# A change to a kernel

A Trainium2 kernel in raw Bass for eight cores. Each change is traced through the code before it is run; then its result is given, and at the end why.

## The inputs

From the reference program:

~~~python
D_MODEL = 1024
BATCH = 8
SEQ = 2048
DEPTH = 4
DEC_BATCH = 128
DEC_SEQ = 1
PAST_LEN = 16384
W_A = D_MODEL
W_B = D_MODEL
W_C = 2 * D_MODEL
POOL_WINDOWS = (2, 4, 8, 16)
POOL_GROUPS = 4
POOL_GW = W_A // POOL_GROUPS
POOL_CTX = 15
SGU_GROUPS = 4
SGU_GW = W_B // SGU_GROUPS
CHUNK = 128
CONV_WIDTH = 3
CONV_CTX = CONV_WIDTH - 1
N_MEM = 256
XA_HEADS = 4
XA_HD = D_MODEL // XA_HEADS
EPS = 1e-6
def setup_inputs(seed: int = 0) -> dict:
    key = jax.random.key(seed)
    ks = jax.random.split(key, 26)
    n_even = (DEPTH + 1) // 2
    n_odd = DEPTH // 2
    def nrm(k, shape, scale=1.0):
        return jax.random.normal(k, shape, jnp.float32) * scale
    return {
        "x_prompt": nrm(ks[0], (BATCH, SEQ, D_MODEL)),
        "x_sample": nrm(ks[1], (DEC_BATCH, DEC_SEQ, D_MODEL)),
        "mem_prompt": nrm(ks[2], (BATCH, N_MEM, D_MODEL)),
        "state_pool": nrm(ks[3], (n_even, DEC_BATCH, POOL_CTX, W_A)),
        "state_conv": nrm(ks[4], (n_odd, DEC_BATCH, CONV_CTX, W_C)),
        "cache_mem_k": nrm(ks[5], (DEPTH, DEC_BATCH, N_MEM, XA_HEADS, XA_HD)),
        "cache_mem_v": nrm(ks[6], (DEPTH, DEC_BATCH, N_MEM, XA_HEADS, XA_HD)),
        "norm_mix_g": 1.0 + nrm(ks[7], (DEPTH, D_MODEL), 0.05),
        "norm_xattn_g": 1.0 + nrm(ks[8], (DEPTH, D_MODEL), 0.05),
        "norm_mem_g": 1.0 + nrm(ks[9], (DEPTH, D_MODEL), 0.05),
        "w_in_ab": nrm(ks[10], (n_even, D_MODEL, 2 * W_A + 3 * W_B), D_MODEL ** -0.5),
        "pool_maps": nrm(ks[11], (n_even, POOL_GROUPS, POOL_GW, POOL_GW), POOL_GW ** -0.5),
        "pool_scale": 0.5 + nrm(ks[12], (n_even, W_A), 0.05),
        "sgu_w": nrm(ks[13], (n_even, SGU_GROUPS, CHUNK, CHUNK), CHUNK ** -0.5),
        "sgu_b": 1.0 + nrm(ks[14], (n_even, SGU_GROUPS, CHUNK), 0.1),
        "sgu_g": 1.0 + nrm(ks[15], (n_even, W_B), 0.05),
        "w_out_ab": nrm(ks[16], (n_even, W_A + W_B, D_MODEL), (W_A + W_B) ** -0.5),
        "w_in_c": nrm(ks[17], (n_odd, D_MODEL, 4 * W_C), D_MODEL ** -0.5),
        "conv_w": nrm(ks[18], (n_odd, CONV_WIDTH, W_C), CONV_WIDTH ** -0.5),
        "w_out_c": nrm(ks[19], (n_odd, W_C, D_MODEL), W_C ** -0.5),
        "w_q": nrm(ks[20], (DEPTH, D_MODEL, D_MODEL), D_MODEL ** -0.5),
        "w_k": nrm(ks[21], (DEPTH, D_MODEL, D_MODEL), D_MODEL ** -0.5),
        "w_v": nrm(ks[22], (DEPTH, D_MODEL, D_MODEL), D_MODEL ** -0.5),
        "w_o": nrm(ks[23], (DEPTH, D_MODEL, D_MODEL), D_MODEL ** -0.5),
        "norm_final_g": 1.0 + nrm(ks[24], (D_MODEL,), 0.05),
    }
~~~

## The kernel

This version passes the check below. Parts that the changes do not touch are left out, as marked.

~~~python
from contextlib import ExitStack
import numpy as np
import concourse.bass as bass
import concourse.mybir as mybir
from concourse.bass_utils import run_bass_kernel_spmd
F32 = mybir.dt.float32
BF16 = mybir.dt.bfloat16
I32 = mybir.dt.int32
AF = mybir.ActivationFunctionType
ALU = mybir.AluOpType
AX = mybir.AxisListType
NCORES = 8
D = 1024
SEQ = 2048
NS = 16
NT = SEQ + NS
DEPTH = 4
EPS = 1e-6
BLK = [(0, 512), (512, 512), (1024, 512), (1536, 512), (2048, NS)]
MBLK = [(0, 416), (416, 416), (832, 416), (1248, 416), (1664, 400)]
# ... lines 21 to 27 left out
    def inc(self, *key):
        self.count += self.step
        self.now[key] = self.count
        return self.sem, self.step
    def at(self, *key):
        return self.sem, (1 if self.known is None else self.known[key])
# ... lines 34 to 39 left out
        return self
def weight_order():
    cols = lambda name, i, r0, c0: (name, i, r0, 8, c0, 256)
# ... lines 43 to 61 stand in the diff
                yield cols("w_out_ab", j, D, q * 256)
        else:
            for half in range(2):
                for q in range(4):
                    for part in (2, 4, 0, 6):
                        yield cols("w_in_c", j, 0, part * D + half * D + q * 256)
                    if half == 0:
                        yield cols("w_k", i, 0, q * 256)
                        yield cols("w_v", i, 0, q * 256)
                for q in range(4):
                    yield cols("w_out_c", j, half * D, q * 256)
        for name in ("w_q", "w_o"):
            for q in range(4):
                yield cols(name, i, 0, q * 256)
W_ORDER = list(weight_order())
def build_program():
    nc = bass.Bass("TRN2", target_bir_lowering=False)
    def din(name, shape):
        return nc.dram_tensor(name, list(shape), F32, kind="ExternalInput").ap()
    def dout(name, shape):
        return nc.dram_tensor(name, list(shape), F32, kind="ExternalOutput").ap()
    xt_d = din("xt", [128, 8, NT]); memt_d = din("memt", [128, 8, 256])
    spool_d = din("spool", [2, NS, 15, D]); spoolt_d = din("spoolt", [2, 128, 8, NS * 15])
# ... lines 85 to 95 left out
    with ExitStack() as st:
# ... lines 97 to 105 left out
        DV = tally("dve_done")
# ... lines 107 to 116 left out
        BL = tally("sgu_b_load", 16)
        PL = tally("state_load", 16)
# ... lines 119 to 124 left out
        YA = sb("YA", [128, 8, NT], BF16)
        WB = sb("WB", [128, NW, 2048], BF16)
        TT = sb("TT", [128, 3, 2080], F32)
        TB = sb("TB", [128, 2, NT], BF16)
# ... lines 129 to 155 left out
        VST = sb("VST", [128, 2], F32)
        EPSC = sb("EPSC", [128, 1], F32)
# ... lines 158 to 165 stand in the diff
        WST = YAf[:, 3072:4096].rearrange("p (j g t) -> p j g t", j=2, g=4)
        SPT = T2[:, 0:1920].rearrange("p (c s r) -> p c s r", c=8, s=NS)
# ... lines 168 to 174 stand in the diff
        def pool_order():
            return [6, 7, 4, 5, 2, 3, 0, 1]
        def keys(n):
            return KV[n % NKV].rearrange("p (c m) -> p c m", c=8)
# ... lines 179 to 188 stand in the diff
        def two(x):
            return x.rearrange("p (a b) -> p a b", a=2)
# ... lines 191 to 200 left out
            return {12: range(0, 4), 13: range(4, 6), 14: range(6, 9), 15: range(9, 11), 17: (11,), 18: (12,),
                    20: (13,), 21: (14,), 23: (15,)}.get(u, ())
# ... lines 203 to 209 stand in the diff
                if b in held:
                    pe.wait_ge(*held[b][0].at(*held[b][1]))
                held[b] = (t, key)
            def acc(t, *key):
                b = ring["b"] % ring["n"]
                if b == ring["kept"]:
                    b = (b + 1) % ring["n"]
                ring["b"] = (b + 1) % ring["n"]
                own(b, t, *key)
                return b
            def weights(*src):
                n = wn["n"]
                wn["n"] += 1
                assert W_ORDER[n] == src
                a, c = src[3], src[5]
                pe.wait_ge(*WL[n % NW].at(n))
# ... lines 226 to 243 stand in the diff
                t0, m = BLK[bi]
                if b is None:
# ... lines 246 to 249 left out
                pe.wait_ge(*AC.at("sq", nn, bi))
                for kc in range(8):
# ... lines 252 to 291 stand in the diff
                pe.wait_ge(*AC.at("msq"))
                for kc in range(8):
                    ins = pe.matmul(PSA[:, b, 0:256], lhsT=onesb[:], rhs=MSQ[:, kc, :], start=(kc == 0), stop=(kc == 7))
# ... lines 295 to 300 stand in the diff
                for jj in range(2):
                    b = acc(AC, "kv", i, q * 4 + jj)
                    GRP["kv", i, q * 4 + jj] = b
                    for kc in range(8):
                        ins = pe.matmul(PSA[:, b, 0:256], lhsT=wv[:, kc, jj * 128:(jj + 1) * 128], rhs=MN[:, kc, :],
                                        start=(kc == 0), stop=(kc == 7))
                    ins.then_inc(*MM.inc("kv", i, q * 4 + jj))
                WUSE[n] = ("kv", i, q * 4 + 1)
                n, wv = wcols(("w_v", i), 0, 8, q * 256, 256)
                for a in range(2):
                    b = acc(AC, "kv", i, q * 4 + 2 + a)
                    GRP["kv", i, q * 4 + 2 + a] = b
                    for kc in range(8):
                        ins = pe.matmul(PSA[:, b, 0:256], lhsT=MN[:, kc, a * 128:(a + 1) * 128], rhs=wv[:, kc, :],
                                        start=(kc == 0), stop=(kc == 7))
                    ins.then_inc(*MM.inc("kv", i, q * 4 + 2 + a))
                WUSE[n] = ("kv", i, q * 4 + 3)
            def even_layer(i):
                j = i // 2
                wab = ("w_in_ab", j)
                def grouped(g):
                    pm = weights("pool_maps", 4 * j + g, 0, 2, 0, 256)
                    pe.wait_ge(*DV.at("pooled", j, g * 2 + 1))
                    for jj in range(2):
                        proj(pm, jj * 128, 2, TB, DV, ("ya", j, g * 2 + jj), table=MBLK)
                nn = 2 * i
                for k, cc in enumerate(pool_order()):
                    g, c0 = cc // 2, cc % 2 * 128
                    if k == 0:
# ... lines 330 to 332 left out
                        wga = wcols(wab, 0, 8, D + g * 256, 256)
                        for bi in range(5):
                            if i == 0 and bi < 4:
                                sums(0, bi + 1)
                            proj(wx, c0, 8, H, AC, ("xa", j, cc), [bi], nn, MBLK)
                            if i and bi < 2:
                                sums(nn, 3 + bi)
                            proj(wga, c0, 8, H, AC, ("ga", j, cc), [bi], None, MBLK)
# ... lines 341 to 343 left out
                    proj(wx, c0, 8, H, AC, ("xa", j, cc), table=MBLK)
                    if k % 2 == 0:
                        grouped(g + 1)
                        wga = wcols(wab, 0, 8, D + g * 256, 256)
# ... lines 348 to 355 stand in the diff
                    for b in vb:
                        own(b, DV, *(("nsv", j) if ti == 16 else ("vn", j, ti)))
                    for q in range(4):
                        for kc in range(8):
                            ins = pe.matmul(PSA[0:m, vb[q // 2], (q % 2) * 256:(q % 2) * 256 + 256],
                                            lhsT=H[:, kc, t0:t0 + m], rhs=wvs[q][1][:, kc, :],
                                            start=(kc == 0), stop=(kc == 7))
                    ins.then_inc(*MM.inc("v", j, ti))
                    for q in range(4):
                        WUSE[wvs[q][0]] = ("v", j, ti)
                def mix_tile(ti):
                    t0, m, par, vb, mb = e1_cfg(ti)
                    vn = TB[0:m, par, 0:1024]
                    if ti == 0:
                        pe.wait_ge(*PO.at("wt"))
                    if ti == 16:
                        own(mb[0], DV, "mixs", j, 7)
# ... lines 373 to 377 left out
                    else:
# ... lines 379 to 381 left out
                        for cc in range(8):
                            ins = pe.matmul(PSA[:, mb[cc // 4], (cc % 4) * 128:(cc % 4) * 128 + 128],
                                            lhsT=vn[:, cc * 128:(cc + 1) * 128], rhs=WT[:, j, cc // 2, :],
# ... lines 385 to 403 stand in the diff
                for half in range(2):
                    for pr in range(4):
                        c0 = half * D + pr * 256
                        for jj in range(2):
                            fc = half * 8 + pr * 2 + jj
                            if fc == 0:
                                wcg = wcols(wc, 0, 8, 2 * D + c0, 256)
                                proj(wcg, 0, 8, H, AC, ("cg", j, 0), [0], 2 * i, MBLK)
                                sums(2 * i, 3)
                                proj(wcg, 0, 8, H, AC, ("cg", j, 0), [1], 2 * i, MBLK)
                                sums(2 * i, 4)
                                proj(wcg, 0, 8, H, AC, ("cg", j, 0), [2], 2 * i, MBLK)
                                wxc = wcols(wc, 0, 8, 4 * D + c0, 256)
                                proj(wxc, 0, 8, H, DV, ("xc", j, 0), range(3), table=MBLK)
                                proj(wcg, 0, 8, H, AC, ("cg", j, 0), [3, 4], 2 * i, MBLK)
                                proj(wxc, 0, 8, H, DV, ("xc", j, 0), [3, 4], table=MBLK)
                            else:
                                wcg = wcg if jj else wcols(wc, 0, 8, 2 * D + c0, 256)
                                proj(wcg, jj * 128, 8, H, AC, ("cg", j, fc), table=MBLK)
                                wxc = wxc if jj else wcols(wc, 0, 8, 4 * D + c0, 256)
                                proj(wxc, jj * 128, 8, H, DV, ("xc", j, fc), table=MBLK)
                            wbg = wbg if jj else wcols(wc, 0, 8, c0, 256)
                            proj(wbg, jj * 128, 8, H, DV, ("bg", j, fc), table=MBLK)
                            wgg = wgg if jj else wcols(wc, 0, 8, 6 * D + c0, 256)
                            proj(wgg, jj * 128, 8, H, AC, ("gg", j, fc), table=MBLK)
# ... lines 429 to 436 stand in the diff
                wq = [wcols(("w_q", i), 0, 8, 0, 256)]
                wo = []
                def queries(dc, bi):
                    proj(wq[dc // 2], (dc % 2) * 128, 8, H, AC, ("q", i, dc), [bi], nn if dc == 0 else None)
                def scores(u):
                    h, bi = unit(u)
                    t0 = BLK[bi][0]
                    pe.wait_ge(*AC.at("q", i, 2 * h + 1, bi))
                    for tp in range(2):
                        b = acc(AC, "ex", i, u, 2 * tp + 1)
                        GRP["s", i, u, tp] = b
                        for k in range(2):
                            t = t0 + tp * 256 + k * 128
                            for dcc in range(2):
                                ins = pe.matmul(PSA[:, b, k * 256:(k + 1) * 256], lhsT=YA[:, 2 * h + dcc, t:t + 128],
# ... lines 452 to 518 left out
                for u in range(16):
# ... lines 520 to 529 left out
                    else:
                        bi, f0 = (u - 12) // 2, u % 2 * 4
                        pe.wait_ge(*DV.at("o", i, 9 + 2 * bi, 1))
                        for fc in range(f0, f0 + 4):
                            if bi == 0 and fc % 2 == 0:
                                wo.append(wcols(("w_o", i), 0, 8, fc * 128, 256))
                            out_group((i, 2), nxt, bi, fc, wo[fc // 2], None)
# ... lines 537 to 542 left out
                    elif u == 11:
# ... lines 544 to 554 left out
                pe.wait_ge(*DV.at("o", i, 13, 1))
                for fc in range(8):
# ... lines 557 to 570 stand in the diff
            def final():
                sums(8, 3)
# ... lines 573 to 581 left out
        def scalar_engine(act):
            def rstd(nn, bi):
# ... lines 584 to 587 left out
                act.activation(out=rs, in_=PSA[:, GRP["ss", nn, bi], 0:n], func=AF.Ln, bias=EPSC[:, 0:1],
                               scale=1.0 / D).then_inc(*AC.inc("ln", nn, bi))
                act.wait_ge(*AC.at("ln", nn, bi))
                act.activation(out=rs, in_=rs, func=AF.Exp, scale=-0.5).then_inc(*AC.inc("rs", nn, bi))
            def square(nn, bi, fc):
                t0, n = BLK[bi]
# ... lines 594 to 597 left out
            def out_group(name, nn, bi, fc):
                act.wait_ge(*DV.at("x", *name, fc, bi))
                square(nn, bi, fc)
                if fc == 1 and bi:
                    rstd(nn, bi - 1)
            def out_last(name, nn):
                act.wait_ge(*DV.at("xs", *name))
# ... lines 605 to 608 left out
            def out_blocks(name, nn):
                for bi in range(4):
                    for fc in range(8):
                        out_group(name, nn, bi, fc)
                out_last(name, nn)
            def memory_sums():
# ... lines 615 to 617 left out
                act.activation(out=RSM[:], in_=PSA[:, GRP["mss"], 0:256], func=AF.Ln, bias=EPSC[:, 0:1],
                               scale=1.0 / D).then_inc(*AC.inc("mln"))
                act.wait_ge(*AC.at("mln"))
                act.activation(out=RSM[:], in_=RSM[:], func=AF.Exp, scale=-0.5).then_inc(*AC.inc("mrs"))
            def memory_kv(i, q):
                for k in range(4):
                    n = q * 4 + k
                    b = GRP["kv", i, n]
                    act.wait_ge(*MM.at("kv", i, n))
                    if q:
                        act.wait_ge(*STK[n % 4].at(i, n - 4))
                        act.wait_ge(*DV.at("kvc", i, n - 4))
                    act.activation(out=mslot(i, n), in_=PSA[:, b, 0:256], func=AF.Copy).then_inc(*AC.inc("kv", i, n))
            def even_layer(i):
# ... lines 632 to 646 left out
                def gates(cc, bi):
                    t0, n = MBLK[bi]
                    b = GRP[("ga", j, cc), bi]
                    act.wait_ge(*MM.at("ga", j, cc, bi))
                    act.activation(out=YA[:, cc, t0:t0 + n], in_=PSA[:, b, 0:n],
# ... lines 652 to 660 left out
                for k, cc in enumerate(pool_order()):
                    if k:
                        act.wait_ge(*DV.at("pooled", j, pool_order()[k - 1]))
# ... lines 664 to 666 left out
                            act.wait_ge(*PO.at("wt"))
                        for bi in range(5):
# ... lines 669 to 674 stand in the diff
                            first_norm(bi + 1)
                        inputs(cc, bi)
                        gates(cc, bi)
                for ti in range(17):
# ... lines 679 to 683 left out
                    act.activation(out=JK[0:m], in_=vps, func=AF.Square, accum_out=vst).then_inc(*AC.inc("vsq", j, ti))
                    act.wait_ge(*AC.at("vsq", j, ti))
                    act.activation(out=vst, in_=vst, func=AF.Ln, bias=EPSC[0:m, 0:1],
# ... lines 687 to 694 stand in the diff
                            b = GRP[("gb", j, cc), bi]
                            act.wait_ge(*MM.at("gb", j, cc, bi))
                            if pr:
                                act.wait_ge(*DV.at("yb", j, cc - 2, bi))
                            elif jj == 0 and bi == 0:
                                act.wait_ge(*MM.at("mix", j, 16))
                            act.activation(out=TB[:, jj, t0:t0 + n], in_=PSA[:, b, 0:n],
                                           func=AF.Silu).then_inc(*AC.inc("gb", j, cc, bi))
                out_blocks((i, 1), 2 * i + 1)
            def odd_layer(i):
                j = i // 2
                act.wait_ge(*DV.at("t1zero", j))
                for fc in range(16):
                    yc, cw = fc % 8, 120 + j * 48 + fc
                    if fc:
                        act.wait_ge(*DV.at("odd", j, fc - 1))
                    for bi, (t0, n) in enumerate(MBLK):
# ... lines 712 to 720 left out
                    act.activation(out=CXS[:, fc, :], in_=T1[:, 2064:2080], func=AF.Copy).then_inc(*AC.inc("cxs", j, fc))
# ... lines 722 to 730 left out
                act.wait_ge(*DV.at("kvc", i, 15))
# ... lines 732 to 734 left out
            def attention(i):
# ... lines 736 to 764 left out
                act.activation(out=YA[:, :, 2048:2064],
                               in_=PSA[:, GRP["qs", i], 0:128].rearrange("p (c s) -> p c s", c=8), func=AF.Copy,
                               scale=-0.0625).then_inc(*AC.inc("qs", i))
                for u in range(16):
# ... lines 769 to 772 left out
                    else:
                        for fc in range(u % 2 * 4, u % 2 * 4 + 4):
                            out_group((i, 2), nxt, (u - 12) // 2, fc)
# ... lines 776 to 779 left out
                    elif u == 11:
                        act.wait_ge(*MM.at("est", i))
                        act.activation(out=ES[:], in_=two(PSA[:, 7, 384:448].bitcast(BF16)),
                                       func=AF.Copy).then_inc(*AC.inc("es", i))
                    if u >= 1:
# ... lines 785 to 791 stand in the diff
                out_last((i, 2), nxt)
            act.wait_ge(*PO.at("epsc"))
# ... lines 794 to 799 left out
        def vector_engine(dve):
            def gain_base(nn):
                return 112 if nn == 8 else (nn // 2) * 8 + (nn % 2) * 32
            def normed(nn, bi, kc0, kc1):
                t0, n = BLK[bi]
# ... lines 805 to 807 left out
                for kc in range(kc0, kc1):
                    out = XP[:, kc, t0:t0 + n] if nn == 8 else H[:, kc, t0:t0 + n]
                    dve.scalar_tensor_tensor(out=out, in0=XP[:, kc, t0:t0 + n], scalar=gcol(gain_base(nn) + kc),
                                             in1=rs, op0=ALU.mult, op1=ALU.mult).then_inc(*DV.inc("h", nn, bi, kc))
            def out_group(name, nn, bi, fc):
                t0, n = BLK[bi]
                b = GRP[("x", *name, fc), bi]
                dve.wait_ge(*MM.at("x", *name, fc, bi))
                dve.tensor_tensor(out=XP[:, fc, t0:t0 + n], in0=PSA[:, b, 0:n], in1=XP[:, fc, t0:t0 + n],
                                  op=ALU.add).then_inc(*DV.inc("x", *name, fc, bi))
                if 2 <= fc <= 5 and bi:
                    normed(nn, bi - 1, 2 * fc - 4, 2 * fc - 2)
            def out_last(name, nn):
                dve.wait_ge(*MM.at("xs", *name))
                dve.tensor_tensor(out=XP[:, :, 2048:2064],
                                  in0=PSA[:, GRP["xs", *name], 0:128].rearrange("p (c s) -> p c s", c=8),
                                  in1=XP[:, :, 2048:2064], op=ALU.add).then_inc(*DV.inc("xs", *name))
                normed(nn, 3, 0, 8)
                normed(nn, 4, 0, 8)
            def out_blocks(name, nn):
                for bi in range(4):
                    for fc in range(8):
                        out_group(name, nn, bi, fc)
                out_last(name, nn)
# ... lines 832 to 838 left out
            def setup():
# ... lines 840 to 854 left out
                dve.wait_ge(*PO.at("ident"))
                for g in range(8):
# ... lines 857 to 867 stand in the diff
            def memory_kv(i, q):
                for k in range(4):
                    n = q * 4 + k
                    out = KT[:, q * 2 + k, :] if k < 2 else VM[:, k - 2, q * 256:(q + 1) * 256]
                    dve.wait_ge(*AC.at("kv", i, n))
                    dve.tensor_copy(out=out, in_=mslot(i, n)).then_inc(*DV.inc("kvc", i, n))
            def even_layer(i):
                j = i // 2
                def pooled(cc):
# ... lines 877 to 889 left out
                    jj = cc % 2
                    if g == 3:
                        if j:
                            dve.wait_ge(*MM.at("xs", i - 1, 2))
                    else:
                        dve.wait_ge(*MM.at("ya", j, g * 2 + 3, 4))
# ... lines 896 to 902 left out
                    dve.scalar_tensor_tensor(out=TB[:, jj, 2048:2064], in0=SM2[:], scalar=1.0 / w,
                                             in1=XAS[:, cc, :], op0=ALU.mult,
                                             op1=ALU.subtract).then_inc(*DV.inc("pooled", j, cc))
                def grouped(g):
                    for jj in range(2):
                        cc = g * 2 + jj
                        for bi, (t0, n) in enumerate(MBLK):
                            b = GRP[("ya", j, cc), bi]
                            dve.wait_ge(*MM.at("ya", j, cc, bi))
                            dve.wait_ge(*AC.at("ga", j, cc, bi))
                            dve.scalar_tensor_tensor(out=YA[:, cc, t0:t0 + n], in0=PSA[:, b, 0:n],
                                                     scalar=gcol(96 + j * 8 + cc), in1=YA[:, cc, t0:t0 + n],
                                                     op0=ALU.mult, op1=ALU.mult).then_inc(*DV.inc("ya", j, cc, bi))
# ... lines 916 to 925 left out
                dve.wait_ge(*DV.at("csum", j, 7))
                dve.memset(T2[:, 0:16], 0.0).then_inc(*DV.inc("t2zero", j))
# ... lines 928 to 936 stand in the diff
                    vps, vst = PSA[0:m, vb[0]:vb[0] + 2, :], VST[0:m, par:par + 1]
                    dve.wait_ge(*AC.at("vrs", j, ti))
# ... lines 939 to 942 left out
                    dve.scalar_tensor_tensor(out=two(TB[0:m, par, 0:1024]), in0=vps, scalar=vst, in1=two(GVT[0:m, :]),
                                             op0=ALU.mult, op1=ALU.mult).then_inc(*DV.inc("vn", j, ti))
                    if ti == 16:
                        dve.scalar_tensor_tensor(out=two(NSV), in0=vps, scalar=vst, in1=two(GVT[0:16, :]),
                                                 op0=ALU.mult, op1=ALU.mult).then_inc(*DV.inc("nsv", j))
                def v_mix(ti):
                    t0, m, par, vb, mb = e1_cfg(ti)
                    dve.wait_ge(*MM.at("mix", j, ti))
                    if ti == 0:
                        dve.wait_ge(*BL.at(j))
                    if ti < 16:
                        dve.tensor_tensor(out=YA[:, :, t0:t0 + 128],
                                          in0=PSA[:, mb[0]:mb[0] + 2, :].rearrange("p a (c t) -> p (a c) t", c=4),
                                          in1=BS8, op=ALU.add).then_inc(*DV.inc("mix", j, ti))
                        return
                    for cc in range(8):
                        ins = dve.tensor_scalar(out=YA[:, cc, 2048:2064], in0=PSA[:, mb[0], cc * 16:(cc + 1) * 16],
# ... lines 960 to 973 stand in the diff
                            b = GRP[("u", j, cc), bi]
                            dve.wait_ge(*MM.at("u", j, cc, bi))
                            if cc == 0 and bi == 0:
                                dve.wait_ge(*DV.at("mixs", j, 7))
                            dve.tensor_tensor(out=YA[:, cc, t0:t0 + n], in0=PSA[:, b, 0:n], in1=YA[:, cc, t0:t0 + n],
# ... lines 979 to 981 left out
                            dve.tensor_tensor(out=YA[:, cc, t0:t0 + n], in0=YA[:, cc, t0:t0 + n],
                                              in1=TB[:, jj, t0:t0 + n], op=ALU.mult).then_inc(*DV.inc("yb", j, cc, bi))
                DV.now["y", i, 1] = DV.count
                out_blocks((i, 1), 2 * i + 1)
            def odd_layer(i):
                j = i // 2
                dve.wait_ge(*PL.at(i))
                for t in (T0, T1, T2):
# ... lines 990 to 992 left out
                for fc in range(16):
                    yc, cw = fc % 8, 120 + j * 48 + fc
                    for bi, (t0, n) in enumerate(MBLK):
# ... lines 996 to 1027 left out
                    ins.then_inc(*DV.inc("odd", j, fc))
# ... lines 1029 to 1037 left out
            def attention(i):
# ... lines 1039 to 1061 left out
                for u in range(16):
# ... lines 1063 to 1066 left out
                    elif u == 9:
# ... lines 1068 to 1070 left out
                    elif u == 10:
# ... lines 1072 to 1078 left out
                    if u >= 12:
                        for fc in range(u % 2 * 4, u % 2 * 4 + 4):
                            out_group((i, 2), nxt, (u - 12) // 2, fc)
                    if u >= 2:
                        mixed(u - 2)
# ... lines 1084 to 1092 stand in the diff
                                in_=PSA[:, 7, 0:128].rearrange("p (c s) -> p c s", c=8)).then_inc(*DV.inc("os", i))
                for fc in range(8):
                    out_group((i, 2), nxt, 3, fc)
# ... lines 1096 to 1103 left out
        def gpsimd_engine(pool):
            wn = {"n": 0}
            def weights(count):
                for _ in range(count):
                    n = wn["n"]
                    wn["n"] += 1
                    a, c = W_ORDER[n][3], W_ORDER[n][5]
                    if n >= NW:
                        pool.wait_ge(*MM.at(*WUSE[n - NW]))
                    pool.dma_start(out=WB[:, n % NW, 0:a * c], in_=wst_d[n][:, 0:a * c]).then_inc(*WL[n % NW].inc(n))
            def cache(i, first, last):
                for k in range(first, last):
                    n = i * 32 + k
                    if k < NKV:
# ... lines 1118 to 1126 stand in the diff
                        pool.wait_ge(*MM.at("kv_use", n - NKV))
                    if k < 16:
                        pool.dma_start(out=keys(n), in_=ckt_d[i, k]).then_inc(*KL[n % NKV].inc(n))
                    else:
                        pool.dma_start(out=values(n), in_=cv_d[i, k - 16]).then_inc(*KL[n % NKV].inc(n))
            pool.memset(onesb[:], 1.0).then_inc(*PO.inc("onesb"))
            pool.memset(EPSC[:], EPS).then_inc(*PO.inc("epsc"))
            weights(4)
# ... lines 1135 to 1141 left out
            weights(2)
            pool.wait_ge(*TL.at(0))
            for j in range(2):
                ins = pool.affine_select(out=WT[:, j], in_=WST[:, j], pattern=[[0, 4], [1, 128]], compare_op=ALU.is_ge,
# ... lines 1146 to 1155 stand in the diff
                weights(2)
                cache(i, 22, 32)
                if i + 1 < DEPTH:
                    weights(6)
        def sync_engine(sp):
            def memory_load(i):
                for kc in range(8):
# ... lines 1163 to 1170 stand in the diff
                        sp.dma_start(out=nmk_d[i][:, q * 2 + k, :], in_=mslot(i, n)).then_inc(*STK[k].inc(i, n))
                    else:
                        sp.dma_start(out=nmv_d[i, k - 2][:, q * 256:(q + 1) * 256],
                                     in_=mslot(i, n)).then_inc(*STK[k].inc(i, n))
            sp.dma_start(out=GV[:], in_=gains_d).then_inc(*GL.inc(0))
            sp.dma_start(out=WSC[:], in_=sgu00_d.partition_broadcast(16)).then_inc(*CL.inc(0))
            for bi in range(5):
                t0, n = BLK[bi]
                sp.dma_start(out=XP[:, :, t0:t0 + n], in_=xt_d[:, :, t0:t0 + n]).then_inc(*XL[bi].inc(0))
            for i in range(DEPTH):
                j = i // 2
                if i:
                    sp.wait_ge(*MM.at("kv_use", i * 32 - 1))
                if i % 2 == 0:
                    sp.dma_start(out=SPT.rearrange("p c s r -> p c (s r)"), in_=spoolt_d[j]).then_inc(*PL.inc(i))
                    if i == 0:
# ... lines 1187 to 1192 stand in the diff
                    sp.dma_start(out=xal_d[j], in_=XAL[:]).then_inc(*STO.inc("xal", j))
                    sp.wait_ge(*STO.at("xal", j))
# ... lines 1195 to 1206 stand in the diff
                    memory_load(i)
                    sp.dma_start(out=nch_d[j], in_=sconv_d[j][:, 1, :]).then_inc(*CP.inc(i))
                    memory_store(i)
                    sp.wait_ge(*AC.at("cxs", j, 15))
                    sp.wait_ge(*STO.at("nsv", j))
                    sp.dma_start(out=cxl_d[j], in_=CXL[:]).then_inc(*STO.inc("cxl", j))
                    sp.wait_ge(*STO.at("cxl", j))
                    sp.dma_start(out=cxs_d[j], in_=CXS[:]).then_inc(*STO.inc("cxs", j))
            for bi in range(5):
                t0, n = BLK[bi]
                sp.wait_ge(*DV.at("h", 8, bi, 7))
                sp.dma_start(out=yt_d[:, :, t0:t0 + n], in_=XP[:, :, t0:t0 + n]).then_inc(*STY[bi % 2].inc(bi))
            sp.wait_ge(*STY[0].at(4))
            sp.wait_ge(*STY[1].at(3))
            sp.wait_ge(*STO.at("cxs", 1))
            sp.wait_ge(*CP.at(3))
            for k in range(4):
                sp.wait_ge(*STK[k].at(3, 12 + k))
# ... lines 1225 to 1237 left out
def kernel(**inputs):
# ... lines 1239 to 1242 left out
    I = {k: np.asarray(v) for k, v in inputs.items()}
    wst = np.zeros((len(W_ORDER), 128, 2048), np.float32)
    for n, (name, i, r0, nk, c0, nc_) in enumerate(W_ORDER):
# ... lines 1246 to 1257 left out
    xp, xs, mem, spl = I["x_prompt"], I["x_sample"], I["mem_prompt"], I["state_pool"]
# ... lines 1259 to 1287 left out
~~~

## The check

Each version is built for the chip and then run in the instruction-level simulator with its race detector on. The run must end, and the outputs must be finite and agree with the reference within bounds. A version can fail by a data race, a semaphore race, a deadlock, NaN or inf, wrong values, a read of memory that it has not written, or a refusal by the build. The simulator fills memory that was never written with NaN and refuses most reads of bytes that still belong to an earlier tile.

## Change 1, to the kernel above

~~~diff
--- before.py
+++ after.py
@@ -43,19 +43,22 @@
     for i in range(DEPTH):
         j = i // 2
         if i % 2 == 0:
+            kv = lambda q: (cols("w_k", i, 0, q * 256), cols("w_v", i, 0, q * 256))
             for g in (3, 2, 1, 0):
                 yield cols("w_in_ab", j, 0, g * 256)
                 if g < 3:
                     yield "pool_maps", 4 * j + g + 1, 0, 2, 0, 256
                 yield cols("w_in_ab", j, 0, D + g * 256)
+            yield from kv(0)
             yield "pool_maps", 4 * j, 0, 2, 0, 256
+            yield from kv(1)
             for q in range(4):
                 yield cols("w_out_ab", j, 0, q * 256)
             for q in range(4):
                 yield cols("w_in_ab", j, 0, 3 * D + q * 256)
+            yield from kv(2)
+            yield from kv(3)
             for q in range(4):
-                yield cols("w_k", i, 0, q * 256)
-                yield cols("w_v", i, 0, q * 256)
                 yield cols("w_in_ab", j, 0, 4 * D + q * 256)
                 yield cols("w_in_ab", j, 0, 2 * D + q * 256)
             for q in range(4):
@@ -158,8 +161,8 @@
         PSA = st.enter_context(nc.psum_tensor("PSA", [128, 8, 512], F32))
         T0, T1, T2 = TT[:, 0, :], TT[:, 1, :], TT[:, 2, :]
         BUF = [T0, T1, T2]
-        GVT = TT[:, 2, 0:1024]
-        BS8 = TT[:, 2, 1024:2048].rearrange("p (c t) -> p c t", c=8)
+        GVT = TT[:, 1, 0:1024]
+        BS8 = TT[:, 1, 1024:2048].rearrange("p (c t) -> p c t", c=8)
         YAf = YA[:].rearrange("p a b -> p (a b)").bitcast(F32)
         MEMT = YAf[:, 0:2048].rearrange("p (k m) -> p k m", k=8)
         MSQ = YA[:].rearrange("p a b -> p (a b)")[:, 4096:6144].rearrange("p (k m) -> p k m", k=8)
@@ -168,7 +171,7 @@
         NSV = T0[0:16, 1040:2064]
         SCXf = SCX[:].rearrange("p f r s -> p (f r s)")
         SS, E64, P64 = SCXf[:, 0:128], SCXf[0:64, 128:384], SCXf[0:64, 384:512].bitcast(BF16)
-        JK = TT[:, 1, :].bitcast(BF16)[:, 2080:3104].rearrange("p (a b) -> p a b", a=2)
+        JK = TT[:, 0, :].bitcast(BF16)[:, 2080:3104].rearrange("p (a b) -> p a b", a=2)
         EE = TB[:, 0, 0:2048].rearrange("p (u k m) -> p u k m", u=2, k=4)
         PT = TB[:, 1, 0:2048].rearrange("p (u a t) -> p u a t", u=2, a=2)
         KV = [TT[:, k // 2, :].bitcast(BF16)[:, (k % 2) * 2048:(k % 2) * 2048 + 2048] for k in range(NKV)]
@@ -179,10 +182,10 @@
         def values(n):
             return KV[n % NKV].rearrange("p (a c) -> p a c", a=2)
         def mnt(i):
-            flat = TB[:, 0, 0:2048] if i % 2 else TT[:, 0, :].bitcast(BF16)[:, 0:2048]
+            flat = TB[:, 0, 0:2048] if i % 2 else TT[:, 2, :].bitcast(BF16)[:, 0:2048]
             return flat.rearrange("p (k m) -> p k m", k=8)
         def mslot(i, n):
-            row = TB[:, 1, :].bitcast(F32) if i % 2 else T1
+            row = TB[:, 1, :].bitcast(F32) if i % 2 else T2[:, 1024:2048]
             return row[:, (n % 4) * 256:(n % 4) * 256 + 256]
         def gcol(c):
             return GV[:, c:c + 1]
@@ -203,7 +206,7 @@
         GRP = {}
         WUSE = {}
         def tensor_engine(pe):
-            ring = {"b": 0, "n": 8, "kept": None}
+            ring = {"b": 0, "n": 8, "kept": None, "wn": 0}
             held = {}
             wn = {"n": 0}
             def own(b, t, *key):
@@ -226,18 +229,22 @@
                 return n, WB[:, n % NW, 0:a * c].rearrange("p (a b) -> p a b", a=a)
             def wcols(wd, r0, nk, c0, ncol):
                 return weights(*wd, r0, nk, c0, ncol)
-            def proj(w, col0, nk, src, t, name, blks=range(5), fresh=None, table=BLK):
+            def proj(w, col0, nk, src, t, name, blks=range(5), fresh=None, table=BLK, order=None,
+                     gate=None):
                 n, wv = w
                 for bi in blks:
                     t0, m = table[bi]
                     b = acc(t, *name, bi)
                     GRP[name, bi] = b
-                    for kc in range(nk):
+                    rows = order if order and bi == blks[0] else list(range(nk))
+                    for kc in rows:
+                        if gate and bi == blks[0] and kc == rows[6]:
+                            pe.wait_ge(*gate)
                         if fresh is not None:
                             for hb in range(t0 // 512, (t0 + m - 1) // 512 + 1):
                                 pe.wait_ge(*DV.at("h", fresh, hb, kc))
                         ins = pe.matmul(PSA[:, b, 0:m], lhsT=wv[:, kc, col0:col0 + 128], rhs=src[:, kc, t0:t0 + m],
-                                        start=(kc == 0), stop=(kc == nk - 1))
+                                        start=(kc == rows[0]), stop=(kc == rows[-1]))
                     ins.then_inc(*MM.inc(*name, bi))
                 WUSE[n] = (*name, blks[-1])
             def sums(nn, bi, b=None):
@@ -252,40 +259,48 @@
                     ins = pe.matmul(PSA[:, b, 0:m], lhsT=onesb[:], rhs=H[:, kc, t0:t0 + m],
                                     start=(kc == 0), stop=(kc == 7))
                 ins.then_inc(*MM.inc("ss", nn, bi))
-            def out_proj(wd, r0, name):
+            def out_proj(wd, r0, name, order, early):
                 for pr in range(4):
                     w = wcols(wd, r0, 8, pr * 256, 256)
                     for jj in range(2):
-                        if pr == 0 and jj == 0:
-                            pe.wait_ge(*DV.at("y", *name))
-                        proj(w, jj * 128, 8, YA, DV, ("x", *name, pr * 2 + jj), table=MBLK)
-            def out_group(name, nn, bi, fc, w, bs):
+                        first = pr == 0 and jj == 0
+                        if first:
+                            pe.wait_ge(*DV.at(*early))
+                        proj(w, jj * 128, 8, YA, DV, ("x", *name, pr * 2 + jj), table=MBLK,
+                             order=order if first else None, gate=DV.at("y", *name) if first else None)
+            def out_group(name, nn, bi, fc, w, bs, early=None):
                 wn, wv = w
+                if early:
+                    pe.wait_ge(*DV.at(*early))
+                proj(w, (fc % 2) * 128, 8, YA, DV, ("x", *name, fc), [bi], gate=DV.at("y", *name) if early else None)
                 if bi == 3:
+                    ring["kept"] = bs if fc < 7 else None
+                    if fc % 2 == 0 and fc:
+                        WUSE[ring["wn"]] = ("x", *name, fc, 3)
+                    ring["wn"] = wn
+                    if fc == 0 and name[1] == 2:
+                        pe.wait_ge(*DV.at("os", name[0]))
                     for kc in range(8):
                         ins = pe.matmul(PSA[:, bs, fc * 16:(fc + 1) * 16],
                                         lhsT=wv[:, kc, (fc % 2) * 128:(fc % 2) * 128 + 128],
                                         rhs=YA[:, kc, 2048:2064], start=(kc == 0), stop=(kc == 7))
-                    ring["kept"] = bs
                     if fc == 7:
                         ins.then_inc(*MM.inc("xs", *name))
-                proj(w, (fc % 2) * 128, 8, YA, DV, ("x", *name, fc), [bi])
-                if fc == 7:
-                    ring["kept"] = None
+                        WUSE[wn] = ("xs", *name)
                 if fc == 1 and bi:
                     sums(nn, bi - 1)
-            def out_blocks(wd, r0, name, nn):
+            def out_blocks(wd, r0, name, nn, early):
                 w = []
                 bs = None
-                pe.wait_ge(*DV.at("y", *name))
                 for bi in range(4):
                     if bi == 3:
                         bs = acc(DV, "xs", *name)
                         GRP["xs", *name] = bs
+                        ring["kept"] = bs
                     for fc in range(8):
                         if bi == 0 and fc % 2 == 0:
                             w.append(wcols(wd, r0, 8, fc * 128, 256))
-                        out_group(name, nn, bi, fc, w[fc // 2], bs)
+                        out_group(name, nn, bi, fc, w[fc // 2], bs, early if bi == 0 and fc == 0 else None)
             def memory_sums():
                 b = acc(AC, "mln")
                 GRP["mss"] = b
@@ -295,6 +310,8 @@
                 ins.then_inc(*MM.inc("mss"))
             def memory_kv(i, q):
                 MN = mnt(i)
+                if i % 2 == 0 and q >= 2:
+                    ring["b"] = 0 if q == 2 else 6
                 n, wv = wcols(("w_k", i), 0, 8, q * 256, 256)
                 if q == 0:
                     pe.wait_ge(*DV.at("mnt", i, 7))
@@ -348,8 +365,10 @@
                     proj(wga, c0, 8, H, AC, ("ga", j, cc), table=MBLK)
                     if i == 0 and k == 1:
                         memory_sums()
+                memory_kv(i, 0)
                 grouped(0)
-                out_proj(("w_out_ab", j), 0, (i, 0))
+                memory_kv(i, 1)
+                out_proj(("w_out_ab", j), 0, (i, 0), [2, 3, 4, 5, 6, 7, 0, 1], ("ya", j, 3, 4))
                 wvs = [wcols(wab, 0, 8, 3 * D + q * 256, 256) for q in range(4)]
                 def v_tile(ti):
                     t0, m, par, vb, mb = e1_cfg(ti)
@@ -385,19 +404,20 @@
                                             start=True, stop=True)
                     ins.then_inc(*MM.inc("mix", j, ti))
                 v_tile(0)
+                memory_kv(i, 2)
                 for ti in range(1, 17):
                     v_tile(ti)
                     mix_tile(ti - 1)
+                memory_kv(i, 3)
                 mix_tile(16)
                 for pr in range(4):
-                    memory_kv(i, pr)
                     wg = wcols(wab, 0, 8, 4 * D + pr * 256, 256)
                     for jj in range(2):
                         proj(wg, jj * 128, 8, H, AC, ("gb", j, pr * 2 + jj), table=MBLK)
                     wu = wcols(wab, 0, 8, 2 * D + pr * 256, 256)
                     for jj in range(2):
                         proj(wu, jj * 128, 8, H, DV, ("u", j, pr * 2 + jj), table=MBLK)
-                out_blocks(("w_out_ab", j), D, (i, 1), 2 * i + 1)
+                out_blocks(("w_out_ab", j), D, (i, 1), 2 * i + 1, ("yb", j, 5, 4))
             def odd_layer(i):
                 j = i // 2
                 wc = ("w_in_c", j)
@@ -429,8 +449,8 @@
                         if half == 0:
                             memory_kv(i, pr)
                     if half == 0:
-                        out_proj(("w_out_c", j), 0, (i, 0))
-                out_blocks(("w_out_c", j), D, (i, 1), 2 * i + 1)
+                        out_proj(("w_out_c", j), 0, (i, 0), list(range(8)), ("odd", j, 5))
+                out_blocks(("w_out_c", j), D, (i, 1), 2 * i + 1, ("odd", j, 13))
             def attention(i):
                 nn, nxt = 2 * i + 1, 2 * i + 2
                 ring["b"], ring["n"] = 0, 7
@@ -557,14 +577,15 @@
                     out_group((i, 2), nxt, 2, fc, wo[fc // 2], None)
                     for s in values_of(16 + fc):
                         sample_mixed(s)
-                    if fc == 1:
+                    if fc == 2:
                         turn(15)
                         mixed(14)
-                    if fc == 3:
+                    if fc == 4:
                         mixed(15)
-                pe.wait_ge(*DV.at("os", i))
                 bs = acc(DV, "xs", i, 2)
                 GRP["xs", i, 2] = bs
+                ring["kept"] = bs
+                pe.wait_ge(*DV.at("o", i, 15, 1))
                 for fc in range(8):
                     out_group((i, 2), nxt, 3, fc, wo[fc // 2], bs)
                 ring["n"] = 8
@@ -669,6 +690,9 @@
                             gates(cc, bi)
                         if i == 0 and k == 1:
                             memory_sums()
+                        if k == 7:
+                            memory_kv(i, 0)
+                            memory_kv(i, 1)
                         continue
                     for bi in range(5):
                         if i == 0 and bi < 4:
@@ -687,8 +711,9 @@
                                    scale=1.0 / D).then_inc(*AC.inc("vln", j, ti))
                     act.wait_ge(*AC.at("vln", j, ti))
                     act.activation(out=vst, in_=vst, func=AF.Exp, scale=-0.5).then_inc(*AC.inc("vrs", j, ti))
+                    if ti in (0, 16):
+                        memory_kv(i, 2 if ti == 0 else 3)
                 for pr in range(4):
-                    memory_kv(i, pr)
                     for jj in range(2):
                         cc = pr * 2 + jj
                         for bi, (t0, n) in enumerate(MBLK):
@@ -785,7 +810,7 @@
                         turned(u - 1)
                 for fc in range(8):
                     out_group((i, 2), nxt, 2, fc)
-                    if fc == 1:
+                    if fc == 2:
                         turned(15)
                 for fc in range(8):
                     out_group((i, 2), nxt, 3, fc)
@@ -857,11 +882,11 @@
                     ins = dve.tensor_scalar(out=DG[:, g, :], in0=ident[0:16, 0:16], scalar1=WSC[:, g:g + 1],
                                             scalar2=None, op0=ALU.mult)
                 ins.then_inc(*DV.inc("dg"))
-            def memory_norm(i):
+            def memory_norm(i, k0=0, k1=8):
                 MN = mnt(i)
                 if i == 0:
                     dve.wait_ge(*AC.at("mrs"))
-                for kc in range(8):
+                for kc in range(k0, k1):
                     dve.wait_ge(*MC[kc % 4].at(i, kc))
                     dve.scalar_tensor_tensor(out=MN[:, kc, :], in0=mslot(i, kc), scalar=gcol(64 + i * 8 + kc),
                                              in1=RSM[:], op0=ALU.mult, op1=ALU.mult).then_inc(*DV.inc("mnt", i, kc))
@@ -928,9 +953,16 @@
                 dve.wait_ge(*DV.at("t2zero", j))
                 for g in (3, 2, 1, 0):
                     pooled(2 * g)
+                    if g == 0:
+                        memory_norm(i, 4, 8)
                     pooled(2 * g + 1)
+                    if g == 0:
+                        memory_kv(i, 0)
                     grouped(g)
+                    if g == 1:
+                        memory_norm(i, 0, 4)
                 DV.now["y", i, 0] = DV.count
+                memory_kv(i, 1)
                 residual((i, 0))
                 def v_norm(ti):
                     t0, m, par, vb, mb = e1_cfg(ti)
@@ -960,14 +992,13 @@
                                                 scalar1=BS8[:, cc, 0:1], scalar2=None, op0=ALU.add)
                     ins.then_inc(*DV.inc("mixs", j, 7))
                 v_norm(0)
+                memory_kv(i, 2)
                 for ti in range(1, 17):
                     v_norm(ti)
                     v_mix(ti - 1)
-                    if ti == 2:
-                        memory_norm(i)
+                memory_kv(i, 3)
                 v_mix(16)
                 for pr in range(4):
-                    memory_kv(i, pr)
                     for jj in range(2):
                         cc = pr * 2 + jj
                         for bi, (t0, n) in enumerate(MBLK):
@@ -1084,9 +1115,9 @@
                 weigh(15)
                 for fc in range(8):
                     out_group((i, 2), nxt, 2, fc)
-                    if fc == 1:
+                    if fc == 2:
                         mixed(14)
-                    if fc == 3:
+                    if fc == 4:
                         mixed(15)
                 dve.wait_ge(*MM.at("kv_use", i * 32 + 31))
                 dve.tensor_copy(out=YA[:, :, 2048:2064],
@@ -1118,9 +1149,9 @@
                         if k == 0 and i % 2:
                             pool.wait_ge(*DV.at("odd", i // 2, 15))
                         elif k == 0:
-                            pool.wait_ge(*DV.at("kvc", i, 15))
+                            pool.wait_ge(*DV.at("mixs", i // 2, 7))
                             pool.wait_ge(*STO.at("nsv", i // 2))
-                        elif k == 2 and i % 2 == 0:
+                        elif k == 4 and i % 2 == 0:
                             for m in range(4):
                                 pool.wait_ge(*STK[m].at(i, 12 + m))
                     else:
@@ -1146,10 +1177,15 @@
                                          fill=0.0, base=0, channel_multiplier=-1)
             ins.then_inc(*PO.inc("wt"))
             for i in range(DEPTH):
-                weights((40 if i % 2 == 0 else 48) - 6)
-                weights(2)
-                cache(i, 0, 6)
-                weights(2)
+                if i % 2 == 0:
+                    weights(32 - 6)
+                    cache(i, 0, 6)
+                    weights(8 + 4)
+                else:
+                    weights(48 - 6)
+                    weights(2)
+                    cache(i, 0, 6)
+                    weights(2)
                 cache(i, 6, 16)
                 weights(2)
                 cache(i, 16, 22)
@@ -1163,8 +1199,8 @@
                     if kc >= 4:
                         sp.wait_ge(*DV.at("mnt", i, kc - 4))
                     sp.dma_start(out=mslot(i, kc), in_=memt_d[:, kc, :]).then_inc(*MC[kc % 4].inc(i, kc))
-            def memory_store(i):
-                for n in range(16):
+            def memory_store(i, n0=0, n1=16):
+                for n in range(n0, n1):
                     q, k = n // 4, n % 4
                     sp.wait_ge(*AC.at("kv", i, n))
                     if k < 2:
@@ -1187,6 +1223,8 @@
                         sp.dma_start(out=WST, in_=sgut_d).then_inc(*TL.inc(0))
                         sp.dma_start(out=MEMT, in_=memt_d).then_inc(*ML.inc(0))
                     sp.dma_start(out=nph_d[j], in_=spool_d[j][:, 1:15, :]).then_inc(*CP.inc(i))
+                    sp.wait_ge(*DV.at("pooled", j, 3))
+                    memory_load(i)
                     sp.wait_ge(*AC.at("xal", j, 1))
                     if j:
                         sp.wait_ge(*STO.at("cxs", 0))
@@ -1195,12 +1233,12 @@
                     sp.dma_start(out=xas_d[j], in_=XAS[:]).then_inc(*STO.inc("xas", j))
                     sp.wait_ge(*DV.at("pooled", j, 1))
                     sp.dma_start(out=GVT, in_=sgug_d[j].partition_broadcast(128)).then_inc(*SL.inc(j))
-                    sp.dma_start(out=TT[:, 2, 1024:2048], in_=sgub_d[j].partition_broadcast(128)).then_inc(*BL.inc(j))
-                    memory_load(i)
+                    sp.dma_start(out=TT[:, 1, 1024:2048], in_=sgub_d[j].partition_broadcast(128)).then_inc(*BL.inc(j))
+                    memory_store(i, 0, 12)
                     sp.wait_ge(*DV.at("nsv", j))
                     sp.wait_ge(*STO.at("xas", j))
                     sp.dma_start(out=nsv_d[j], in_=NSV).then_inc(*STO.inc("nsv", j))
-                    memory_store(i)
+                    memory_store(i, 12, 16)
                 else:
                     sp.dma_start(out=SCX[:], in_=sconvt_d[j]).then_inc(*PL.inc(i))
                     sp.wait_ge(*MM.at("pv", i - 1, 15, 1))
~~~

### Trace

1. The diff, hunk by hunk.
 - `weight_order`: even layers move the four w_k/w_v pairs: kv(0) before pool_maps 4j, kv(1) after it, kv(2) and kv(3) after the 3D columns.
 - `GVT`, `BS8` move from TT row 2 to row 1; `JK` from row 1 to row 0 (bf16 2080:3104); even `mnt` from T0 to T2 (first 1024 floats); even `mslot` from T1 to T2[1024:2048].
 - `proj` gains `order` and `gate`; `out_proj`, `out_group` and `out_blocks` gain an early wait plus a gate at the seventh row; the 16-column samples follow the block-3 projection; `kept` and WUSE change.
 - PE `memory_kv` sets the ring to 0 or 6 for even q 2, 3; the calls move on PE, ACT and DVE; `memory_norm` is split in halves.
 - Attention tail: fc 1/3 become 2/4, and the `os` wait moves into `out_group`.
 - Pool: cache gates and weight counts. SP: `memory_load` moves earlier and the store is split 0–12 and 12–16.

2. Does PE consume weights in the new order? PE even layer: x3, ga3, then x2, `grouped(3)`, ga2, and so on to x0, `grouped(1)`, ga0; then `memory_kv(i, 0)`, `grouped(0)`, `memory_kv(i, 1)`, out_proj, four 3D blocks, kv 2, kv 3, and the 4D/2D pairs. `weight_order` yields g=3: x, ga; g=2: x, pool 4j+3, ga; ... g=0: x, pool 4j+1, ga; kv0, pool 4j, kv1, w_out, 3D, kv2, kv3. They match. `v_tile` takes no new weights, so `assert W_ORDER[n] == src` holds.

3. Pool weight counts. Even layer entries: 8 in_ab + 4 pool + 8 kv + 4 out + 4 v + 8 gate/u + 4 out = 40, then w_q/w_o 8, so 48. The even branch issues 26 + 12 = 38, then 2 + 2 + 6 = 48 with the 6 prefetched. Odd: 32 + 8 + 8 = 48 and 8 more, 56; 42+2+2+2+2+6 = 56. The even one tallies with the earlier 34+2+2.. = 48.
 The cache is now queued at weight 32 of the layer, after kv3 (entries 12 + 8 + 4 + 4 = 28) and four of the gate entries. cache(0,6) waits for `mixs` and `nsv`; `mixs` needs v tiles and kv2/kv3, which are entries up to 28, already issued. The slot waits for weights before 32 use WUSE of entries NW earlier, whose writers run before. No cycle appears: `mixs` on DVE comes after `memory_kv(i,3)`, which needs weights 26 and 27 only.

4. WUSE in the pool's waits. For out_group: `proj` sets WUSE[wn] = ("x", name, fc, bi), then for bi 3 the sample matmuls also read the slot. At fc=0, `ring["wn"]` becomes w0. At fc=1, WUSE[w0] = x fc 1 bi 3, then samples for fc 1 read w0 after that increment. At fc=2, `WUSE[ring["wn"]]` sets w0 to ("x",...,2,3), whose increment comes after the fc=1 samples in PE order. MATMULs complete in program order, as the Trainium skill's tensor engine page states. At fc=7, WUSE[w3] = ("xs"). w1 gets x 4, w2 gets x 6. All slot reads are covered.
 Are the pool closures traced after PE? Pool's `weights` read `WUSE` already in the old kernel; the tracing order is unchanged.

5. `kept` bank. In out_blocks `ring["kept"] = bs` is set before fc 0 and acc skips it. At fc = 7 the proj runs with kept still set from fc 6, then None before the samples. The `sums(nn, 2)` at fc=1 skips it too. In a later acc the own/held wait for "xs" protects bs. The fc 1 of bank bs shares nothing with others. For attention, ring n=7: `bs` acc'd, `own` waits its last holder. Bank 7 holds os. Closes.

6. Attention `os` wait: samples read YA[:, :, 2048:2064], written by DVE copy `os`. `pe.wait_ge(*DV.at("os", name[0]))` at fc 0, bi 3 precedes them. DVE does os after `kv_use 31` and before block-3 groups; PE `sample_mixed` precedes. PE's proj at fc=0 block 3 needs `("o", i, 15, 1)`, waited explicitly. `mixed(15)` on DVE follows out_group 2 fc 4, which needs x 2 fc 4 on PE; PE emits `mixed(15)` after fc 4. ACT `turned(15)` follows the square of fc 2; PE `turn(15)` after fc 2. The three orders agree: PE at `mixed(14)` after fc 2 needs AC turned 14, earlier.
 Ring allocation: acc inside turn/mixed waits previous holders; these are `pt` 14, `o` 13, the sums of block 1 and x fc 2, which ACT and DVE consume in order before. No inversion is visible.

7. Early gates. out_proj even: early ("ya", j, 3, 4), order [2..7,0,1], gate at rows[6]=0. DVE `grouped` order is g=3,2,1,0, so ya 3 is the last of g 1: rows 2–7 are complete. Row 0 waits for "y" i 0, set `DV.now["y", i, 0] = DV.count` after grouped(0). `start` and `stop` follow rows[0], rows[-1]. The gate is only on the first block; later ones follow it in PE order.
 DVE then does memory_kv(i,1), residual; PE does memory_kv(1) before out_proj. Agreed. 
 Second out_blocks even: ("yb", j, 5, 4) then gate row 6: rows 0–5 need yb 0–5; order is cc ascending. Gate "y" i 1. Odd: half 0 rows 0–7 with ("odd", j, 5), gate row 6 needs "y" i 0; half 1 fc 13 maps yc 5. Does YA row yc for half 1 overwrite unread data? That part is in left-out odd code and unchanged.
 
8. memory_kv on PE for q=0 lands between ga0 and `grouped(0)`. It waits `mnt i 7`. DVE writes mnt 4–7 between pooled(0) and pooled(1); then `memory_kv(i,0)` before `grouped(0)`. PE grouped(0) waits pooled 1, given by DVE before memory_kv 0. PE's kv 0 needs mnt 7: DVE pooled(0) needs xa 0 from ACT, `ya` 3 from PE grouped(1), done. ACT runs gates for k=7, cc 1, then memory_kv 0, 1. The ACT kv 1 waits `kvc i, n-4`, from DVE memory_kv 0, and STK from SP. DVE grouped(0) needs PE ya. PE kv 1 banks: acc waits DV `ya`. ACT kv 1 needs SP store of n 0–3, which needs SP to reach memory_store(0,12).

9. SP path before that store: waits pooled 3, `memory_load`, xal 1, the xas stores, pooled 1, GVT/BS8 loads, then store 0–12. memory_load at kc≥4 waits mnt kc-4, DVE after grouped(1): mnt 0–3 need MC loads kc 0–3, issued without a wait on mnt. DVE mnt 4–7 needs loads 4–7, each after mnt 0–3. pooled 1 comes after mnt 7. Store 8–11 needs ACT kv 2, which comes after v tile 0. `nsv` on SP comes after store 11; store 12–15 needs kv 3 on ACT after v tile 16. DVE memory_kv 3 comes after v_norm(16), nsv. No cycle.

10. Buffers in T2. Is T2 free at memory_load, which waits only for pooled 3? SPT uses T2[0:1920] for pool state; the printed `t2zero` line follows `csum j 7`, so the pool state is consumed before. But `pooled` may use T2 as a scan buffer. `dve.memset(T2[:, 0:16], 0.0)` suggests T2 is a padded working buffer, and `BUF` has T0, T1, T2; the lines of `pooled` (877–889 and 896–902) are left out. mslot sits in T2[1024:2048] and mnt in T2[0:1024], live while pooled(0), pooled(1) run. For g = 1 (cc 2,3: w=4) and g=0 (w=2) the number of passes drops with w: log2 gives 4, 3, 2, 1. With doubling sums the buffer T0 takes the input and T1 takes the one pass for w=2; T2 would be needed from the second pass. The waiting on pooled 3, the last cc of g=1, and the memory_norm halves after it match exactly: g=0 needs only two buffers. The deciding lines are left out; the choice of `pooled` j 3 is consistent with it.

11. T1 for GVT/BS8: loads wait pooled 1, the last pooled. T1 is no longer used by pooled after that. T0 holds JK at floats 1040:1552 and NSV in T0[0:16,1040:2064]. JK is junk written by ACT per v tile, through ti 16. ACT's first JK write needs `v` 0 from PE, behind gate "y" i 0, behind every `pooled`. NSV is written by DVE after `vrs` 16, and ACT's last JK write is `vsq` 16, waited before `vrs`. Ordered.

12. Cache into T0/T1/T2. Taking the printed layout `TT[:, k // 2, :]`, k = 0, 1 overwrite T0: `nsv` store wait covers the read. k = 2, 3 overwrite T1: GVT's last read is `nsv`, BS8's last is v_mix(16), and `mixs` covers both. k = 4, 5 overwrite T2: STK 12..15 covers the stores; DVE's `kvc` 15 and PE's reads of mnt precede `mixs`. The gate's move from k==2 to k==4 follows the buffer.

13. Banks for kv 2 and kv 3: banks 0–3, then 6, 7, 0, 1. `own` waits each previous holder; at kv 2 these are residual x groups or vn 0, and DVE emits residual and v_norm(0) before memory_kv 2. At kv 3 they are vn/nsv 16 and mix 15 at latest; DVE emits v_norm(16), v_mix(15) before memory_kv 3. The bank numbers of `e1_cfg` are left out, but any choice resolves without a cycle.

14. Forecast: the printed lines close every moved access. The riskiest is memory_load and mnt in T2 while pooled(0) and pooled(1) still run, resting on `sp.wait_ge(*DV.at("pooled", j, 3))` and on window 2 needing no third buffer. If it does not close, a race or wrong values would come first; a pass is expected.

Verdict before the run: it passes the check (chance of passing: 77 in 100).

### Result

The version failed with a data race.

~~~text
RaceCondition: Single-core race (core 0)
WRITE(TT) without proper synchronization with prior op READ(TT) that updates store_kv0 to 192, but this WRITE only waited on store_kv0 >= 176. Both are SDMA packets (numbered per (queue, engine) ring, over the whole run, in the order their producers registered them): prior is packets on HWDGE queue of SP (qSPDynamicHW) engines 0,1,2,3,4,5,6,7,8,9,10,11,12,13,14,15 (#95 on engine 0); current is packets on SWDGE queue 0 (qPoolDynamic) engines 0,1,2,3,4,5,6,7,8,9,10,11,12,13,14,15 (#201 on engine 0): different DMA queues, and nothing but a waited semaphore orders packets across queues. Remedy: wa [cut]
Prior Instruction I-31454 :  SP DMACopy out=[dt.float32@nmk_set+525824:[[2048, 128], [1, 256]]] in=[dt.float32@TT_set+5184:[[6240, 128], [1, 256]]] queue=qSPDynamicHW mode=Copy oob_is_err=True cce_op=AluOpType.bypass single_packet=False ant_dge_precooked=True  update:S[store_kv0]+=16
Current Instruction I-31017 :  PL DMACopy out=[dt.bfloat16@TT_set+10368:[[12480, 128], [1, 2048]]] in=[dt.float32@ckt_set+8650752:[[2048, 128], [1, 2048]]] queue=qPoolDynamic mode=Copy oob_is_err=True cce_op=AluOpType.bypass single_packet=False ant_dge_precooked=False  update:S[kv_slot5]+=16
~~~

## Trying a fix

The prior read is SP's store of `mslot(2, 12)`: nmk offset 525824 is layer 2, row 6, and TT offset 5184 is `T2[1024:]`. It brings store_kv0 to 192, the twelfth increment of 16. The current write is Pool's load of `ckt_d[2, 1]`, on kv_slot5, and its bf16 offset 10368 is the same address. The write waited only for 176. The message's remedy is cut. Step 12 took k for the slot, but `keys(n)` uses `n % NKV` with n = 32i + k. Six slots make n = 64, 65 slots 4 and 5, so layer 2 enters T2 at k = 0. Change 1's move of `mslot` to T2 with the gate `k == 4` suits layer 0 only. The four STK waits must precede the first T2 slot in both even layers, so the gate belongs on the slot number.

~~~diff
--- before.py
+++ after.py
@@ -1152,5 +1152,5 @@
                             pool.wait_ge(*DV.at("mixs", i // 2, 7))
                             pool.wait_ge(*STO.at("nsv", i // 2))
-                        elif k == 4 and i % 2 == 0:
+                        if n % NKV == 4 and i % 2 == 0:
                             for m in range(4):
                                 pool.wait_ge(*STK[m].at(i, 12 + m))
~~~

Layer 0 still waits at k = 4. Layer 2 now waits at k = 0, after `mixs` and `nsv`, before either T2 load. The last four stores need ACT's `kv` 12 to 15 and SP's `nsv` store, both fed by weights already issued, so no cycle arises. T0 and T1 stay covered by `nsv` and `mixs` in any slot order. The remaining risk is a later fault in layers 2 or 3 that this race hid; most of their pattern already ran in layers 0 and 1. Chance of passing: 87 in 100.

The patched version passed the check.

The pass confirms that the STK gate keyed to `n % NKV` closes the race and that it hid no later fault that the check can find; the patched version was not run on a chip. It cures the fault and keeps all of change 1. The cause says the waits "must precede the first T2 slot", but slot 4 is `T2[0:1024]`, which holds `mnt`; only slot 5 holds `mslot`, so one cache load waits earlier than needed.

## Why change 1 failed

The rule is `KV[n % NKV]` with `n = i * 32 + k`, so the T2 slots come up at a different k in each even layer. In the kernel before change 1, even `mslot` lay in the first 1024 floats of T1, slot 2. That slot is reached at k = 2 in layer 0 and at k = 4 in layer 2, so the wait at `k == 2` preceded both.

A chip would be exposed too: the Trainium skill's DMA page says that nothing but a completion semaphore orders DMAs across queues, so stored memory keys could be cache bytes (not run).

The trace in hindsight. Step 12 went wrong. It read `TT[:, k // 2, :]` with the loop's k as the slot number, and concluded "k = 4, 5 overwrite T2: STK 12..15 covers the stores". In that list k is the slot, while the cache loop forms `n = i * 32 + k`. Of the even layers, the assumption holds for layer 0 only. In layer 2, 64 % 6 = 4, so k = 0 to 5 gives slots 4, 5, 0, 1, 2, 3. Three TT rows with two slots each give NKV = 6, so this was computable before the run.

The same step's statements that k = 0, 1 overwrite T0 and k = 2, 3 overwrite T1 also fail in layer 2, harmlessly, since `mixs` and the `nsv` store are waited for at k = 0. Its sentence that the gate's move "follows the buffer" is false for layer 2. Step 14's claim that "the printed lines close every moved access" is false for the same reason. It ranked T2's early use as the riskiest access, but the fault is in T2's late reuse; the patched version passed with the early use unchanged.

To carry over. When a change moves a buffer that shares slots with a rotating cache, and a wait is tied to the loop counter, compute the slot index for every layer that reuses it, since a layer's first entry need not start at slot 0.
